# A change to a kernel

A Trainium2 kernel in Tile for eight cores. Each change is traced through the code before it is run; then its result is given, and at the end why.

## The inputs

From the reference program:

~~~python
D_MODEL = 1024
BATCH = 1
SEQ = 256
DEPTH = 2
N_MIXERS = 4
D_FF = 2816
N_MOD = 9
EPS = 1e-6
Q_BLOCK = 128
GRID_W = 64
POOL_WINDOWS = (2, 4, 8, 16)
N_POOL = len(POOL_WINDOWS)
POOL_GROUP = D_MODEL // N_POOL
DIFF_HEADS = 8
DIFF_HEAD_DIM = D_MODEL // DIFF_HEADS // 2
DIFF_V_DIM = 2 * DIFF_HEAD_DIM
ROPE_THETA = 500000.0
ROT_DIM = DIFF_HEAD_DIM // 4
GQA_HEADS = 8
GQA_KV_HEADS = 2
GQA_HEAD_DIM = D_MODEL // GQA_HEADS
GQA_GROUP = GQA_HEADS // GQA_KV_HEADS
GQA_Q_DIM = GQA_HEADS * GQA_HEAD_DIM
GQA_KV_DIM = GQA_KV_HEADS * GQA_HEAD_DIM
AXIAL_THETA = 10000.0
AXIAL_DIM = GQA_HEAD_DIM // 2
CONV_WIDTH = 3
kernel_name = "hybrid_interleaved_adaln_encoder"
_drawn_inputs = setup_float32
def setup_float32(seed: int = 0) -> dict:
    key = jax.random.key(0)
    ks = jax.random.split(key, 24)
    def nrm(k, shape, scale):
        return jax.random.normal(k, shape, jnp.float32) * scale
    D = D_MODEL
    return {
        "x": nrm(ks[0], (BATCH, SEQ, D), 1.0),
        "c": nrm(ks[1], (BATCH, D), 1.0),
        "mod_w": nrm(ks[2], (DEPTH, D, N_MOD * D), 0.5 * D ** -0.5),
        "mod_b": nrm(ks[3], (DEPTH, N_MOD * D), 0.02),
        "norm_g": 1.0 + nrm(ks[4], (DEPTH, 3, D), 0.1),
        "ffn_w_gu": nrm(ks[5], (DEPTH, 2, D, 2 * D_FF), D ** -0.5),
        "ffn_w_down": nrm(ks[6], (DEPTH, 2, D_FF, D), D_FF ** -0.5),
        "pool_w": nrm(ks[7], (N_POOL, POOL_GROUP, POOL_GROUP), POOL_GROUP ** -0.5),
        "pool_scale": 1.0 + nrm(ks[8], (D,), 0.1),
        "diff_w_qkv": nrm(ks[9], (D, 3 * D), D ** -0.5),
        "diff_lambda": nrm(ks[10], (4, DIFF_HEAD_DIM), 0.1),
        "diff_subln_g": 1.0 + nrm(ks[11], (DIFF_V_DIM,), 0.1),
        "diff_w_o": nrm(ks[12], (D, D), D ** -0.5),
        "gqa_w_qkv": nrm(ks[13], (D, GQA_Q_DIM + 2 * GQA_KV_DIM), D ** -0.5),
        "gqa_q_norm_g": 1.0 + nrm(ks[14], (GQA_HEAD_DIM,), 0.1),
        "gqa_k_norm_g": 1.0 + nrm(ks[15], (GQA_HEAD_DIM,), 0.1),
        "gqa_w_o": nrm(ks[16], (D, D), D ** -0.5),
        "conv_w_in": nrm(ks[17], (D, 3 * D), D ** -0.5),
        "conv_w": nrm(ks[18], (CONV_WIDTH, D), CONV_WIDTH ** -0.5),
        "conv_w_out": nrm(ks[19], (D, D), D ** -0.5),
        "final_g": 1.0 + nrm(ks[20], (D,), 0.1),
    }
def setup_float32(seed=0):
    import zlib
    import numpy as np
    out = dict(_drawn_inputs(seed))
    spreads = {}
    factors = {'diff_lambda': 2.956, 'diff_subln_g': 2.836}
    for name, (base, spread) in spreads.items():
        noise = np.random.default_rng([zlib.crc32(name.encode()), seed]).standard_normal(out[name].shape)
        drawn = base * np.exp(spread * noise) if base else spread * noise
        out[name] = __import__('jax').numpy.asarray(drawn.astype(out[name].dtype))
    for name, factor in factors.items():
        out[name] = (out[name] * factor).astype(out[name].dtype)
    return out
def setup_inputs():
    return {k: jnp.asarray(v).astype(jnp.bfloat16) for k, v in setup_float32(0).items()}
~~~

## The kernel

This version passes the check below.

~~~python
import math
import ml_dtypes
import numpy as np
import concourse.bass as bass
from concourse import mybir
F32 = mybir.dt.float32
BF = mybir.dt.bfloat16
I32 = mybir.dt.int32
ACTF = mybir.ActivationFunctionType
OP = mybir.AluOpType
AX = mybir.AxisListType
CORES = ("core_a", "core_b", "hbm")
EPS = 1e-6
FF = 352
LAM_INIT = 0.8 - 0.6 * math.exp(-0.3)
def input_shard_spec():
    return {
        "c": (None, CORES),
        "mod_w": (None, CORES, None),
        "ffn_w_down": (None, None, CORES, None),
        "diff_w_o": (CORES, None),
    }
def _tables():
    ident = np.eye(128, dtype=np.float32)
    rot = np.zeros((128, 128), np.float32)
    for b in (0, 64):
        for d in range(8):
            rot[b + d, b + d + 8] = -1.0
            rot[b + d + 8, b + d] = 1.0
    cb = np.concatenate([ident, rot.T, np.full((128, 128), 1.0 / 1024, np.float32),
                         np.full((128, 128), 1.0 / 128, np.float32), np.zeros((128, 256), np.float32)], axis=1)
    left = np.float32(EPS)
    for k in range(3):
        part = np.float32(ml_dtypes.bfloat16(left))
        cb[k, 512:640] = part
        left = np.float32(left - part)
    cb[0:3, 640:768] = 1.0
    inv = 1.0 / (500000.0 ** (np.arange(0, 16, 2, dtype=np.float64) / 16))
    ang = np.arange(256)[None, :] * inv[:, None]
    cs = np.ones((128, 256), np.float32)
    sn = np.zeros((128, 256), np.float32)
    for b in (0, 64):
        for h in (0, 8):
            cs[b + h:b + h + 8] = np.cos(ang)
            sn[b + h:b + h + 8] = np.sin(ang)
    rope = np.concatenate([cs, sn], axis=1)
    pool = np.zeros((8, 2, 96), np.float32)
    for r in range(8):
        for s in range(2):
            t = 128 * s + 16 * r + np.arange(16)
            for g, w in enumerate((2, 4, 8, 16)):
                cnt = np.clip(t + w // 2, 0, 256) - np.clip(t - w // 2, 0, 256)
                pool[r, s, g * 16:(g + 1) * 16] = 1.0 / cnt
            tw = 128 * s + 16 * r - 8 + np.arange(32)
            pool[r, s, 64:96] = (tw >= 0) & (tw < 256)
    pool = np.repeat(pool.reshape(8, 1, 192), 128, axis=1).reshape(1024, 192)
    return cb.astype(ml_dtypes.bfloat16), rope, np.ascontiguousarray(pool)
def kernel(tc, ins, outs):
    E = mybir.EngineType
    with tc.manual_schedule(engines={E.PE, E.DVE, E.Activation, E.Pool, E.SP}):
        _body(tc, ins, outs)
def _body(tc, ins, outs):
    nc = tc.nc
    v, sc, pe, gp = nc.vector, nc.scalar, nc.tensor, nc.gpsimd
    G = [list(range(8))]
    cb_np, rope_np, pool_np = _tables()
    cb_d = nc.inline_tensor(cb_np, name="cb_tab")
    rope_d = nc.inline_tensor(rope_np, name="rope_tab")
    pool_d = nc.inline_tensor(pool_np, name="pool_tab")
    with (
        tc.sbuf_pool(name="wt", bufs=1) as W,
        tc.sbuf_pool(name="wk", bufs=2) as K,
        tc.psum_pool(name="ps", bufs=3) as PS,
    ):
        def wt(shape, dt, name, tag=None):
            return W.tile(shape, dt, name=name, tag=tag or name)
        def ps_gu(shape=(128, 512), dt=F32):
            return PS.tile(list(shape), dt, name="gu", tag="gu", bufs=5)
        ps_y = ps_gu
        def ps_r(shape=(128, 512), dt=F32):
            return PS.tile(list(shape), dt, name="rd", tag="rd", bufs=1)
        x_sb = wt([128, 2, 1024], BF, "x_sb", "wg11")
        xn = wt([128, 2, 1024], BF, "xn", "wu11")
        xTp = wt([128, 8, 272], BF, "xTp", "wd11")
        h0 = wt([128, 8, 272], BF, "h0", "wqkv")
        c_sb = wt([128, 1], BF, "c_sb")
        lamb = wt([128, 256], BF, "lamb")
        cb = wt([128, 768], BF, "cb")
        tr1 = wt([128, 128], BF, "tr1")
        tr2 = wt([128, 128], BF, "tr2")
        poolt = wt([128, 192], F32, "poolt")
        subg = wt([128, 1], BF, "subg")
        MP = ((0, 16), (16, 32), (48, 24))
        modw = [[None] * 3, [None] * 3]
        wg = [[None, None], [None, None]]
        wu = [[None, None], [None, None]]
        wd = [[None, None], [None, None]]
        late = {}
        def q_mod(l, i):
            b, n = MP[i]
            modw[l][i] = t = wt([128, n * 128], BF, f"modw{l}{i}", f"modw{i}")
            h = n * 64 if n > 16 else n * 128
            for k in range(0, n * 128, h):
                yield h * 128 * 2 / 3.3e5, t[:, k:k + h], ins["mod_w"][l][:, b * 128 + k:b * 128 + k + h]
        def q_gu(l, j, which):
            src = ins["ffn_w_gu"][l][j].rearrange("(c p) f -> p c f", p=128)
            t = (wg, wu)[which]
            t[l][j] = wt([128, 8, FF], BF, f"w{which}{l}{j}", f"w{'gu'[which]}{l}{j}")
            for k in range(0, 8, 4):
                yield 1.1, t[l][j][:, k:k + 4, :], src[:, k:k + 4, bass.ds(pid_s * FF + 2816 * which, FF)]
        def q_d(l, j):
            src = ins["ffn_w_down"][l][j]
            t = wd[l][j] = wt([128, 3, 1024], BF, f"wd{l}{j}")
            yield 1.56, t[:, 0:2, :], src[0:256, :].rearrange("(a p) d -> p a d", p=128)
            yield 0.6, t[0:96, 2, :], src[256:352, :]
        def q_small():
            yield 0.1, tr2[0:72, :], ins["mod_b"][1].rearrange("(b p) -> b p", p=128)
            yield 0.05, tr2[72:80, :], ins["pool_scale"].rearrange("(c p) -> c p", p=128)
            yield 0.05, tr2[80:88, :], ins["final_g"].rearrange("(c p) -> c p", p=128)
            yield 0.3, poolt[:], pool_d[bass.ds(pid_s * 128, 128), :]
            yield 0.2, lamb[:], ins["diff_lambda"].rearrange("a d -> (a d)").partition_broadcast(128)
            yield 0.1, subg[:], ins["diff_subln_g"].rearrange("(p a) -> p a", a=1)
        def q_pool():
            late["pw"] = t = wt([128, 8, 256], BF, "pw")
            yield 1.6, t[:], ins["pool_w"].rearrange("g (k p) e -> p (g k) e", p=128)
        def q_qkv():
            qsrc = ins["diff_w_qkv"].rearrange("(c p) f -> p c f", p=128)
            late["wqkv"] = t = wt([128, 8, 3, 128], BF, "wqkv")
            for i in range(3):
                yield 1.46, t[:, :, i, :], qsrc[:, :, bass.ds(pid_s * 128 + 1024 * i, 128)]
        def q_att():
            late["rope"] = t = wt([128, 512], F32, "rope")
            yield 0.8, t[:], rope_d[:, :]
            late["wo"] = t = wt([128, 1024], BF, "wo")
            yield 0.8, t[:], ins["diff_w_o"][:, :]
        def stream(*gens):
            for key, g in gens:
                for item in g:
                    yield key, item
                done.add(key)
        done = set()
        def pull(gen, budget=1e9, until=None, gate=None):
            while budget > 0 and (until is None or until not in done):
                got = next(gen, None)
                if got is None:
                    break
                _, (cost, o, i) = got
                ld = nc.sync.dma_start(out=o, in_=i)
                budget -= cost
                if gate is not None:
                    tc.add_manual_dep(ld.ins, gate.ins.name,
                                      mybir.DependencyInfo(mybir.DependencyClass.Sync, mybir.DependencyReason.DATA),
                                      reason="the send goes first")
        junk = wt([128, 2], F32, "junk")
        gp.memset(junk[:], 0.0)
        nc.sync.dma_start(out=x_sb[:, 0, :], in_=ins["x"][0][0:128, :])
        sc.dma_start(out=c_sb[:], in_=ins["c"].rearrange("a p -> p a"))
        nc.sync.dma_start(out=x_sb[:, 1, :], in_=ins["x"][0][128:256, :])
        sc.activation(out=junk[:], in_=junk[:], func=ACTF.Silu)
        pull(stream((None, q_mod(0, 0))))
        nc.sync.dma_start(out=cb[:], in_=cb_d[:, :])
        nc.sync.dma_start(out=tr1[0:72, :], in_=ins["mod_b"][0].rearrange("(b p) -> b p", p=128))
        nc.sync.dma_start(out=tr1[72:120, :], in_=ins["norm_g"].rearrange("l n (c p) -> (l n c) p", p=128))
        pid_s = nc.sync.partition_id()
        pid_v = nc.vector.partition_id()
        pull(stream((None, q_gu(0, 0, 1))))
        rest = stream(("gu00", q_gu(0, 0, 0)), ("m01", q_mod(0, 1)), ("wd00", q_d(0, 0)), ("m02", q_mod(0, 2)),
                      ("small", q_small()),
                      ("pw", q_pool()), ("gu01", q_gu(0, 1, 0)), ("gu01", q_gu(0, 1, 1)), ("wd01", q_d(0, 1)),
                      ("m10", q_mod(1, 0)), ("m11", q_mod(1, 1)), ("gu10", q_gu(1, 0, 0)), ("gu10", q_gu(1, 0, 1)),
                      ("wd10", q_d(1, 0)), ("m12", q_mod(1, 2)),
                      ("qkv", q_qkv()), ("att", q_att()), ("gu11", q_gu(1, 1, 0)), ("gu11", q_gu(1, 1, 1)),
                      ("wd11", q_d(1, 1)), ("end", iter(())))
        ident = cb[:, 0:128]
        rotT = cb[:, 128:256]
        ones_d = cb[:, 256:384]
        ones_e = cb[:, 384:512]
        eps3 = cb[0:3, 512:640]
        one3 = cb[0:3, 640:768]
        m_in = [[wt([128, n], F32, f"m_in{l}{i}") for i, (_, n) in enumerate(MP)] for l in range(2)]
        m_out = [[wt([128, 8, n], F32, f"m_out{l}{i}") for i, (_, n) in enumerate(MP)] for l in range(2)]
        rs_w = [32, 16, 16, 16, 16]
        rs_out = [[wt([128, 8, 8, rs_w[i]], BF, f"rs{i}{s}") for s in range(2)] for i in range(5)]
        ag_out = [[wt([128, 8, 8, 16], BF, f"ag{i}{s}") for s in range(2)] for i in range(4)]
        fin_out = [wt([128, 1024], BF, f"fo{s}") for s in range(2)]
        shared = [t[:] for t in fin_out] + [t[:] for a in rs_out + ag_out + m_out for t in a]
        nsem = len(shared)
        with tc.collective(replica_groups=G, shared_outs=shared, sems=nsem) as cc:
            sems = list(cc.sems)
            def send(out, src, last, budget=0.0, until=None, **kw):
                s = sems.pop(0)
                inc = cc.remote_dma_broadcast_einops(out, src, remote_sem=s, **kw)
                pull(rest, budget, until, gate=last)
                cc.wait_inc(s, inc, acquire=[out])
            def gather(out, src, last, budget=0.0):
                send(out, src, last, repeat="R p c w -> S p R c w", budget=budget)
            def scatter(out, src, last, budget=4.6):
                send(out, src, last, rearrange="R p S c w -> S p R c w", budget=budget)
            def need(key):
                pull(rest, until=key)
            def rsqrt(out, m, between=None):
                w = m.shape[-1]
                n = m.shape[0]
                a = K.tile([n, w], F32, name="na_", tag=f"na{n}_{w}")
                v.tensor_scalar(out=out.bitcast(I32), in0=m.bitcast(I32), scalar1=-0.5, scalar2=1594953887.0,
                                op0=OP.mult, op1=OP.add)
                v.tensor_tensor(out=a[:], in0=out, in1=out, op=OP.mult)
                v.tensor_tensor(out=a[:], in0=a[:], in1=m, op=OP.mult)
                if between is not None:
                    between()
                v.scalar_tensor_tensor(out=a[:], in0=a[:], scalar=-2.25330509, in1=a[:], op0=OP.add, op1=OP.mult)
                v.scalar_tensor_tensor(out=out, in0=a[:], scalar=2.28251872, in1=out, op0=OP.add, op1=OP.mult)
            zt = wt([128, 512], BF, "zt")
            v.memset(zt[:], 0.0)
            cact = wt([128, 1], BF, "cact")
            sc.activation(out=cact[:], in_=c_sb[:], func=ACTF.Silu)
            def mod_part(l, i, delay=False, **kw):
                n = MP[i][1]
                p = ps_r()
                for b in range(n):
                    pe.matmul(p[:, b:b + 1], lhsT=modw[l][i][:, b * 128:(b + 1) * 128],
                              rhs=cact[:], start=True, stop=True)
                last = sc.activation(out=m_in[l][i][:], in_=p[:, 0:n], func=ACTF.Copy)
                if delay:
                    return lambda: send(m_out[l][i][:], m_in[l][i][:], last, repeat="R p b -> S p R b", **kw)
                send(m_out[l][i][:], m_in[l][i][:], last, repeat="R p b -> S p R b", **kw)
            mod = [wt([128, 72], F32, f"mod{l}") for l in range(2)]
            def mod_done(l, i):
                b0, n = MP[i]
                v.tensor_reduce(out=mod[l][:, b0:b0 + n], in_=m_out[l][i][:].rearrange("p r b -> p b r"),
                                axis=AX.X, op=OP.add)
                src = pt[l][:, b0:b0 + n]
                v.tensor_tensor(out=mod[l][:, b0:b0 + n], in0=mod[l][:, b0:b0 + n], in1=src, op=OP.add)
                for f, k in ((make_A, 0),) if i == 0 else ((make_G, 0), (make_A, 1)) if i == 1 else ((make_G, 1), (make_A, 2), (make_G, 2)):
                    f(l, k)
            v.memset(xTp[:, :, 0:8], 0.0)
            v.memset(xTp[:, :, 264:272], 0.0)
            v.memset(h0[:, :, 0:8], 0.0)
            v.memset(h0[:, :, 264:272], 0.0)
            ss = wt([128, 2], F32, "ss")
            rst = wt([128, 2], F32, "rst")
            sc.activation(out=xn[:, 0, :], in_=x_sb[:, 0, :], func=ACTF.Square, accum_out=ss[:, 0:1])
            v.scalar_tensor_tensor(out=xn[:, 1, :], in0=x_sb[:, 1, :], scalar=1.0, in1=x_sb[:, 1, :],
                                   op0=OP.mult, op1=OP.mult, accum_out=ss[:, 1:2])
            v.tensor_scalar(out=ss[:], in0=ss[:], scalar1=1.0 / 1024, scalar2=EPS, op0=OP.mult, op1=OP.add)
            rsqrt(rst[:], ss[:])
            for a in range(2):
                v.tensor_scalar(out=xn[:, a, :], in0=x_sb[:, a, :], scalar1=rst[:, a:a + 1], scalar2=None, op0=OP.mult)
            def warm(n, w=512):
                p = ps_gu()
                for _ in range(n):
                    pe.matmul(p[:, 0:w], lhsT=zt[:, 0:128], rhs=zt[:, 0:w], start=True, stop=True)
            warm(12)
            mod_part(0, 0, budget=1e9, until="wd00")
            warm(4)
            pt = [wt([128, n], F32, f"pt{n}") for n in (120, 88)]
            def tabs(t, i, n):
                p = ps_r((128, 1024), BF)
                pe.transpose(p[:, 0:n], t[0:n, :], ident[0:n, 0:n])
                sc.activation(out=pt[i][:], in_=p[:, 0:n], func=ACTF.Copy)
            tabs(tr1, 0, 120)
            xnp = [ps_y((128, 4, 256), BF) for _ in range(2)]
            for a in range(2):
                for c in range(8):
                    pe.transpose(xnp[c // 4][:, c % 4, a * 128:(a + 1) * 128], xn[:, a, c * 128:(c + 1) * 128], ident)
            gT = [[pt[0][:, 72 + (l * 3 + n) * 8:72 + (l * 3 + n) * 8 + 8] for n in range(3)] for l in range(2)]
            pscale = pt[1][:, 72:80]
            fing = pt[1][:, 80:88]
            def blk(l, j):
                return mod[l][:, 8 * j:8 * j + 8]
            A = [[wt([128, 8], F32, f"A{l}{n}") for n in range(3)] for l in range(2)]
            B = [[blk(l, 3 * n) for n in range(3)] for l in range(2)]
            Gt = [[wt([128, 8], F32, f"G{l}{n}") for n in range(3)] for l in range(2)]
            def make_A(l, n):
                v.scalar_tensor_tensor(out=A[l][n][:], in0=blk(l, 3 * n + 1), scalar=1.0, in1=gT[l][n],
                                       op0=OP.add, op1=OP.mult)
            def make_G(l, n):
                g = blk(l, 3 * n + 2)
                if n == 1 and l == 0:
                    v.tensor_tensor(out=Gt[l][n][:], in0=g, in1=pscale, op=OP.mult)
                else:
                    v.tensor_scalar(out=Gt[l][n][:], in0=g, scalar1=0.5 if n != 1 else 1.0, scalar2=None, op0=OP.mult)
            mod_done(0, 0)
            def affine(eng, out, in_, a, b):
                if eng is sc:
                    sc.activation(out=out, in_=in_, func=ACTF.Identity, scale=a, bias=b)
                else:
                    v.tensor_scalar(out=out, in0=in_, scalar1=a, scalar2=b, op0=OP.mult, op1=OP.add)
            for lo, hi in ((0, 136), (136, 256)):
                for c in (0, 4, 1, 5, 2, 6, 3, 7):
                    affine((sc, v)[c // 4], h0[:, c, 8 + lo:8 + hi], xnp[c // 4][:, c % 4, lo:hi],
                           A[0][0][:, c:c + 1], B[0][0][:, c:c + 1])
            xw = [wt([128, 8, 32], BF, f"xw{s}") for s in range(2)]
            def windows():
                for a in range(2):
                    p = ps_y((128, 8, 128), BF)
                    for c in range(8):
                        pe.transpose(p[:, c, :], x_sb[:, a, c * 128:(c + 1) * 128], ident)
                    v.tensor_copy(out=xTp[:, :, 8 + 128 * a:136 + 128 * a], in_=p[:])
                for s in range(2):
                    v.tensor_copy(out=xw[s][:], in_=xTp[:, :, bass.ds(pid_v * 16 + 128 * s, 32)])
            def ffn_gen(hch, n, l, j, ns, i_rs, s, budget=4.6, acts=(0, 2), ahead=0):
                need(f"gu{l}{j}")
                hid = K.tile([128, 3, n], BF, name="hid", tag=f"hid{n}")
                need(f"wd{l}{j}")
                w = 32 if n == 144 else 16
                ys = K.tile([128, 8, 8, w], BF, name="ys", tag="ys")
                ps = {}
                def part(cp, fs, hs=(0, 1)):
                    if cp not in ps:
                        ps[cp] = ps_y()
                    for h in hs:
                        c = 2 * cp + h
                        for f in fs:
                            m = 96 if f == 2 else 128
                            pe.matmul(ps[cp][:, h * n:(h + 1) * n], lhsT=wd[l][j][0:m, f, c * 128:(c + 1) * 128],
                                      rhs=hid[0:m, f, :], start=f == 0, stop=f == 2, skip_group_check=True)
                for f in range(3):
                    m = 96 if f == 2 else 128
                    p = ps_gu()
                    ex = K.tile([128, n], F32, name="ex", tag="ex", bufs=3)
                    for k, wk in ((1, wu[l][j]), (0, wg[l][j])):
                        for c in range(8):
                            pe.matmul(p[0:m, k * n:(k + 1) * n], lhsT=wk[:, c, f * 128:f * 128 + m], rhs=hch(c),
                                      start=c == 0, stop=c == 7)
                        if k == 1:
                            yield
                    sc.activation(out=ex[0:m, :], in_=p[0:m, 0:n], func=ACTF.Silu)
                    if f == 2:
                        for cp in range(ahead):
                            part(cp, (0, 1), (0,))
                    yield
                    v.tensor_tensor(out=hid[0:m, f, :], in0=ex[0:m, :], in1=p[0:m, n:2 * n], op=OP.mult)
                    yield
                for cp in range(4):
                    part(cp, (2,) if cp < ahead else (0, 1, 2), (0,))
                    part(cp, (0, 1, 2), (1,))
                    last = evac(cp in acts, ys, ps[cp], n, cp, Gt[l][ns], w)
                    if cp == 3:
                        scatter(rs_out[i_rs][s][:], ys[:], last, budget)
                    yield
            def evac(act, ys, p, n, cp, gate, w):
                src = p[:, 0:2 * n]
                if act:
                    for h in range(2):
                        c = 2 * cp + h
                        view = bass.AP(src.tensor, src.offset + h * n, [list(src.ap[0]), [16, 8], [1, w]])
                        last = sc.activation(out=ys[:, :, c, :], in_=view, func=ACTF.Copy, scale=gate[:, c:c + 1])
                    return last
                view = bass.AP(src.tensor, src.offset, [list(src.ap[0]), [16, 8], [n, 2], [1, w]])
                g = gate[:, 2 * cp:2 * cp + 2].unsqueeze(1).unsqueeze(3).to_broadcast([128, 8, 2, w])
                return v.tensor_tensor(out=ys[:, :, 2 * cp:2 * cp + 2, :], in0=view, in1=g, op=OP.mult)
            def reduce_psum(rs, w, extra=None, bank=ps_r):
                p = bank((128, 8, w))
                if extra is not None:
                    pe.matmul(p[:], lhsT=ident, rhs=extra, start=True, stop=False)
                for r in range(8):
                    pe.matmul(p[:], lhsT=ident, rhs=rs[:, r, :, :], start=r == 0 and extra is None, stop=r == 7)
                return p
            xps = [PS.tile([128, 8, 16], F32, name=f"xps{s}", tag=f"xps{s}", bufs=1) for s in range(2)]
            def seed(s, x):
                xh = K.tile([128, 8, 16], BF, name="xh", tag="xh")
                xl = K.tile([128, 8, 16], BF, name="xl", tag="xl")
                v.tensor_copy(out=xh[:], in_=x)
                v.tensor_tensor(out=xl[:], in0=x, in1=xh[:], op=OP.subtract)
                pe.matmul(xps[s][:], lhsT=ident, rhs=xh[:], start=True, stop=False)
                pe.matmul(xps[s][:], lhsT=ident, rhs=xl[:], start=False, stop=True)
            def reduce_add(rs, s):
                for r in range(8):
                    pe.matmul(xps[s][:], lhsT=ident, rhs=rs[:, r, :, :], start=False, stop=r == 7,
                              skip_group_check=True)
                return xps[s]
            def bc_c(t, w):
                return t.unsqueeze(2).to_broadcast([128, 8, w])
            hook = [None, None]
            def norm(x, w, a, b, out, sq_act=False):
                sq = K.tile([128, 8, w], BF, name="sq", tag=f"sq{w}")
                if sq_act:
                    sc.activation(out=sq[:], in_=x, func=ACTF.Square)
                else:
                    v.tensor_tensor(out=sq[:], in0=x, in1=x, op=OP.mult)
                xa = K.tile([128, 8, w], F32, name="xa", tag=f"xa{w}")
                v.tensor_tensor(out=xa[:], in0=x, in1=bc_c(a, w), op=OP.mult)
                yield
                p = ps_r((128, w))
                pe.matmul(p[:], lhsT=eps3, rhs=one3[:, 0:w], start=True, stop=False)
                for c in range(8):
                    pe.matmul(p[:], lhsT=ones_d, rhs=sq[:, c, :], start=False, stop=c == 7)
                r = K.tile([128, w], F32, name="rs", tag=f"rs{w}")
                rsqrt(r[:], p[:], lambda: hook[0] and hook[0]())
                yield
                rb = r[:].unsqueeze(1).to_broadcast([128, 8, w])
                if b is None:
                    return v.tensor_tensor(out=out, in0=xa[:], in1=rb, op=OP.mult)
                v.tensor_tensor(out=xa[:], in0=xa[:], in1=rb, op=OP.mult)
                if hook[1] is not None:
                    hook[1]()
                return v.tensor_tensor(out=out, in0=xa[:], in1=b, op=OP.add)
            def norm_gather(x, l, n, i, s, sq_act=False):
                h = K.tile([128, 8, 16], BF, name="hs", tag="hs", bufs=4)
                last = yield from norm(x, 16, A[l][n][:], bc_c(B[l][n], 16), h[:], sq_act)
                gather(ag_out[i][s][:], h[:], last, 6.6 if i == 0 and s == 0 else 0.0)
            def chain(i_rs, s, l, n, i):
                x = reduce_add(rs_out[i_rs][s], s)
                yield from norm_gather(x[:], l, n, i, s, True)
            def final_chain(s):
                x = reduce_add(rs_out[4][s], s)
                sq = K.tile([128, 8, 16], BF, name="sq", tag="sq16")
                sc.activation(out=sq[:], in_=x[:], func=ACTF.Square)
                h = K.tile([128, 8, 16], BF, name="hs", tag="hs", bufs=4)
                v.tensor_tensor(out=h[:], in0=x[:], in1=bc_c(fing, 16), op=OP.mult)
                yield
                pm = ps_r((16, 1))
                pe.matmul(pm[:], lhsT=one3[:, 0:16], rhs=eps3[:, 0:1], start=True, stop=False)
                for c in range(8):
                    pe.matmul(pm[:], lhsT=sq[:, c, :], rhs=ones_d[:, 0:1], start=False, stop=c == 7)
                p0, p1 = ps_gu((16, 4, 128), BF), ps_gu((16, 4, 128), BF)
                for c in range(8):
                    pe.transpose((p0, p1)[c // 4][:, c % 4, :], h[:, c, :], ident)
                r = K.tile([16, 1], F32, name="fr", tag="fr")
                rsqrt(r[:], pm[:])
                yield
                ft = K.tile([16, 8, 128], BF, name="ft", tag="ys")
                sc.activation(out=ft[:, 0:4, :], in_=p0[:], func=ACTF.Copy, scale=r[:])
                last = v.tensor_scalar(out=ft[:, 4:8, :], in0=p1[:], scalar1=r[:], scalar2=None, op0=OP.mult)
                send(fin_out[s][:], ft[:].rearrange("p c d -> p (c d)"), last, repeat="R p f -> S (R p) f")
            pinv = [poolt[:, 96 * s:96 * s + 64].rearrange("p (g t) -> p g t", g=4) for s in range(2)]
            pmask = [poolt[:, 96 * s + 64:96 * s + 96] for s in range(2)]
            def pool_chain(s):
                pw = late["pw"]
                bm = wt([128, 8, 32], F32, f"bm{s}")
                v.tensor_tensor(out=bm[:], in0=bc_c(B[0][1], 32),
                                in1=pmask[s].unsqueeze(1).to_broadcast([128, 8, 32]), op=OP.mult)
                x1 = reduce_psum(rs_out[0][s], 32, xw[s][:], ps_gu)
                h = K.tile([128, 8, 32], F32, name="hw", tag="hw")
                xk = K.tile([128, 8, 16], F32, name="xk", tag="xk")
                g = norm(x1[:], 32, A[0][1][:], bm[:], h[:], sq_act=True)
                next(g)
                sc.activation(out=xk[:], in_=x1[:, :, 8:24], func=ACTF.Copy)
                yield
                yield from g
                t2 = K.tile([128, 8, 32], F32, name="t2", tag="t2")
                t4 = K.tile([128, 6, 32], F32, name="t4", tag="t4")
                t8 = K.tile([128, 4, 32], F32, name="t8", tag="t8")
                t16 = K.tile([128, 2, 16], F32, name="t16", tag="t16")
                v.tensor_tensor(out=t2[:, :, 1:32], in0=h[:, :, 0:31], in1=h[:, :, 1:32], op=OP.add)
                v.tensor_tensor(out=t4[:, :, 2:31], in0=t2[:, 2:8, 1:30], in1=t2[:, 2:8, 3:32], op=OP.add)
                v.tensor_tensor(out=t8[:, :, 4:29], in0=t4[:, 2:6, 2:27], in1=t4[:, 2:6, 6:31], op=OP.add)
                v.tensor_tensor(out=t16[:], in0=t8[:, 2:4, 4:20], in1=t8[:, 2:4, 12:28], op=OP.add)
                d = K.tile([128, 8, 16], F32, name="pd", tag="pd")
                parts = (t2[:, 0:2, 8:24], t4[:, 0:2, 8:24], t8[:, 0:2, 8:24], t16[:])
                for g in range(4):
                    v.tensor_tensor(out=d[:, 2 * g:2 * g + 2, :], in0=parts[g],
                                    in1=pinv[s][:, g, :].unsqueeze(1).to_broadcast([128, 2, 16]), op=OP.mult)
                db = K.tile([128, 8, 16], BF, name="pdb", tag="pdb")
                v.tensor_tensor(out=db[:], in0=d[:], in1=h[:, :, 8:24], op=OP.subtract)
                yield
                p = ps_gu((128, 8, 16))
                for g in range(4):
                    for e in range(2):
                        for k in range(2):
                            pe.matmul(p[:, 2 * g + e, :], lhsT=pw[:, 2 * g + k, e * 128:(e + 1) * 128],
                                      rhs=db[:, 2 * g + k, :], start=k == 0, stop=k == 1)
                x2 = K.tile([128, 8, 16], F32, name="x2", tag="x2")
                v.tensor_tensor(out=x2[:], in0=p[:], in1=bc_c(Gt[0][1][:], 16), op=OP.mult)
                v.tensor_tensor(out=x2[:], in0=x2[:], in1=xk[:], op=OP.add)
                yield from norm_gather(x2[:], 0, 2, 0, s)
                yield
                seed(s, x2[:])
            def hcols(i, s):
                return lambda c: ag_out[i][s][:, :, c, :]
            def run(*order):
                for g in order:
                    next(g, None)
            def pair(f, ch, mid=None, done=None):
                run(f, f, f, f)
                if done is not None:
                    done()
                run(ch, f)
                hook[0] = lambda: run(f)
                run(ch)
                hook[0] = None
                run(f, f)
                later = mid() if mid is not None else None
                hook[1] = lambda: run(f)
                run(ch)
                hook[1] = None
                if later is not None:
                    later()
                for g in (ch, f):
                    for _ in g:
                        pass
            fa = ffn_gen(lambda c: h0[:, c, 0:144], 144, 0, 0, 0, 0, 0, 6.0)
            run(*[fa] * 9)
            mod_part(0, 1, budget=1e9, until="small")
            windows()
            mod_done(0, 1)
            run(*[fa] * 4)
            fb = ffn_gen(lambda c: h0[:, c, 128:272], 144, 0, 0, 0, 0, 1, 4.6, acts=(0, 1, 2, 3))
            run(*[fb] * 9)
            tabs(tr2, 1, 88)
            need("m02")
            mod_part(0, 2)
            need("pw")
            pa = pool_chain(0)
            run(pa, fb, fb, pa, fb, fb, pa)
            mod_done(0, 2)
            pb = pool_chain(1)
            run(pa, pa, pb, pa, pb)
            warm(5)
            run(pb)
            fa = ffn_gen(hcols(0, 0), 128, 0, 1, 2, 1, 0, 2.0)
            run(fa, fa, fa, fa, pb, fa, fa, pb, fa, pb, fa, fa)
            def mods(l, i, delay=True):
                need(f"m{l}{i}")
                return mod_part(l, i, delay)
            mods(1, 0, False)
            run(pa)
            run(*[fa] * 4)
            run(pb)
            mod_done(1, 0)
            pair(ffn_gen(hcols(0, 1), 128, 0, 1, 2, 1, 1, ahead=3), chain(1, 0, 1, 0, 1), lambda: mods(1, 1))
            pair(ffn_gen(hcols(1, 0), 128, 1, 0, 0, 2, 0, ahead=3), chain(1, 1, 1, 0, 1), lambda: mods(1, 2), lambda: mod_done(1, 1))
            lprod = K.tile([128, 2, 64], F32, name="lprod")
            lsum = K.tile([128, 2], F32, name="lsum")
            lexp = K.tile([128, 2], F32, name="lexp")
            nlam = wt([128, 1], F32, "nlam")
            lv = lamb[:].rearrange("p (a b d) -> p a b d", a=2, b=2)
            v.tensor_tensor(out=lprod[:], in0=lv[:, :, 0, :], in1=lv[:, :, 1, :], op=OP.mult)
            v.tensor_reduce(out=lsum[:], in_=lprod[:], axis=AX.X, op=OP.add)
            qz = [wt([128, 2, 128], BF, f"qz{s}") for s in range(2)]
            kz = wt([128, 256], BF, "kz")
            vz = [wt([128, 128], BF, f"vz{s}") for s in range(2)]
            gsub = wt([128, 1], F32, "gsub")
            v.tensor_scalar(out=gsub[:], in0=subg[:], scalar1=1.0 - LAM_INIT, scalar2=None, op0=OP.mult)
            for s in range(2):
                v.memset(qz[s][:], 0.0)
            pair(ffn_gen(hcols(1, 1), 128, 1, 0, 0, 2, 1, ahead=3), chain(2, 0, 1, 1, 2))
            need("att")
            wqkv, rope, wo = late["wqkv"], late["rope"], late["wo"]
            wos = wt([128, 1024], BF, "wos", "wo_s")
            sc.activation(out=lexp[:], in_=lsum[:], func=ACTF.Exp)
            def qkv(s):
                hc = hcols(2, s)
                pk, pq, pv = ps_gu(), ps_y(), ps_gu()
                for i, p in ((1, pk), (0, pq), (2, pv)):
                    if i == 2:
                        yield
                    for c in range(8):
                        pe.matmul(p[:, 0:128], lhsT=wqkv[:, c, i, :], rhs=hc(c), start=c == 0, stop=c == 7)
                    if i == 2:
                        break
                    qk = K.tile([128, 128], BF, name="qk", tag=f"qk{i}")
                    if i == 1:
                        kk = qk
                        v.tensor_copy(out=kk[:], in_=pk[:, 0:128])
                    else:
                        qq = qk
                        sc.activation(out=qq[:], in_=pq[:, 0:128], func=ACTF.Copy, scale=0.125)
                    if i == 0:
                        cs = rope[:, s * 128:s * 128 + 128]
                        sn = rope[:, 256 + s * 128:256 + s * 128 + 128]
                        for src, qside in ((kk, False), (qq, True)):
                            pr = ps_gu((128, 128))
                            pe.matmul(pr[:], lhsT=rotT, rhs=src[:], start=True, stop=True)
                            t1 = K.tile([128, 128], F32, name="qt1", tag="qt1")
                            t2 = K.tile([128, 128], F32, name="qt2", tag="qt2")
                            v.tensor_tensor(out=t1[:], in0=src[:], in1=cs, op=OP.mult)
                            v.tensor_tensor(out=t2[:], in0=pr[:], in1=sn, op=OP.mult)
                            if not qside:
                                v.tensor_tensor(out=kz[:, s * 128:s * 128 + 128], in0=t1[:], in1=t2[:], op=OP.add)
                                yield
                            else:
                                for h in range(2):
                                    q = slice(64 * h, 64 * h + 64)
                                    v.tensor_tensor(out=qz[s][q, h, :], in0=t1[q, :], in1=t2[q, :], op=OP.add)
                vt = K.tile([128, 128], BF, name="vt", tag="vt")
                sc.activation(out=vt[:], in_=pv[:, 0:128], func=ACTF.Copy)
                pvt = ps_y((128, 128), BF)
                pe.transpose(pvt[:], vt[:], ident)
                yield
                sc.activation(out=vz[s][:], in_=pvt[:], func=ACTF.Copy)
            def attend(s):
                p = ps_gu((128, 2, 256))
                for h in range(2):
                    pe.matmul(p[:, h, :], lhsT=qz[s][:, h, :], rhs=kz[:], start=True, stop=True)
                yield
                nm = K.tile([128, 2], F32, name="nm", tag="nm")
                for h in range(2):
                    v.tensor_reduce(out=nm[:, h:h + 1], in_=p[:, h, :], axis=AX.X, op=OP.max, negate=True)
                yield
                P = K.tile([128, 2, 256], BF, name="P", tag="xa32")
                sm = K.tile([128, 2], F32, name="sm", tag="sm")
                for h in range(2):
                    sc.activation(out=P[:, h, :], in_=p[:, h, :], func=ACTF.Exp, bias=nm[:, h:h + 1],
                                  accum_out=sm[:, h:h + 1])
                yield
                rc = K.tile([128, 2], F32, name="rc", tag="rc")
                v.reciprocal(out=rc[:], in_=sm[:])
                dg = K.tile([128, 2, 128], BF, name="dg", tag="dg")
                v.tensor_scalar(out=dg[:, 0, :], in0=ident, scalar1=rc[:, 0:1], scalar2=None, op0=OP.mult)
                v.tensor_scalar(out=dg[:, 1, :], in0=ident, scalar1=rc[:, 1:2], scalar2=nlam[:], op0=OP.mult, op1=OP.mult)
                yield
                pa = ps_gu((128, 2, 128))
                for k in range(2):
                    for h in range(2):
                        pe.matmul(pa[:, k, :], lhsT=P[:, h, k * 128:(k + 1) * 128], rhs=dg[:, h, :], start=h == 0, stop=h == 1)
                aT = K.tile([128, 2, 128], BF, name="aT", tag="aT")
                v.tensor_copy(out=aT[:], in_=pa[:])
                yield
                po = ps_gu((128, 128))
                for k in range(2):
                    pe.matmul(po[:], lhsT=aT[:, k, :], rhs=vz[k][:], start=k == 0, stop=k == 1)
                oq = K.tile([128, 128], F32, name="oq", tag="oq")
                so = K.tile([128, 1], F32, name="so", tag="so")
                sc.activation(out=oq[:], in_=po[:], func=ACTF.Square, accum_out=so[:])
                yield
                ro = K.tile([128, 1], F32, name="ro", tag="ro")
                v.tensor_scalar(out=so[:], in0=so[:], scalar1=1.0 / 128, scalar2=EPS, op0=OP.mult, op1=OP.add)
                rsqrt(ro[:], so[:], lambda: hook[0] and hook[0]())
                on = K.tile([128, 128], BF, name="on", tag="on")
                v.tensor_scalar(out=on[:], in0=po[:], scalar1=ro[:], scalar2=None, op0=OP.mult)
                yield
                pt_ = ps_r((128, 128), BF)
                pe.transpose(pt_[:], on[:], ident)
                onT = K.tile([128, 128], BF, name="onT", tag="onT")
                sc.activation(out=onT[:], in_=pt_[:], func=ACTF.Copy)
                yield
                y = K.tile([128, 8, 8, 16], BF, name="ys", tag="ys")
                for cp in (1, 0, 3, 2):
                    p = (ps_y, ps_gu)[cp % 2]()
                    for h in range(2):
                        c = 2 * cp + h
                        pe.matmul(p[:, h * 128:(h + 1) * 128], lhsT=wos[:, c * 128:(c + 1) * 128], rhs=onT[:], start=True, stop=True)
                    last = evac(cp in (0, 2), y, p, 128, cp, Gt[1][1], 16)
                scatter(rs_out[3][s][:], y[:], last)
            qa = qkv(0)
            run(qa, qa, qa, qa)
            v.tensor_scalar(out=wos[:], in0=wo[:], scalar1=gsub[:], scalar2=None, op0=OP.mult)
            v.tensor_tensor(out=nlam[:], in0=lexp[:, 1:2], in1=lexp[:, 0:1], op=OP.subtract)
            v.tensor_scalar(out=nlam[:], in0=nlam[:], scalar1=-LAM_INIT, scalar2=None, op0=OP.add)
            cb2 = chain(2, 1, 1, 1, 2)
            run(cb2, cb2, cb2, cb2)
            mod_done(1, 2)
            warm(7)
            qb = qkv(1)
            run(qb)
            aa, ab = attend(0), attend(1)
            run(aa, aa, qb, aa, ab, qb, aa, ab, ab, qb, aa, ab, aa)
            hook[0] = lambda: run(ab)
            run(aa)
            hook[0] = None
            run(ab, aa, ab, aa, ab, ab)
            ca = chain(3, 0, 1, 2, 3)
            cb2 = chain(3, 1, 1, 2, 3)
            run(ca)
            sc.activation(out=junk[:], in_=nlam[:].to_broadcast([128, 2]), func=ACTF.Silu)
            run(ca, ca, ca)
            run(*[cb2] * 4)
            fa = ffn_gen(hcols(3, 0), 128, 1, 1, 2, 4, 0, 0.0)
            warm(4)
            for _ in fa:
                pass
            fb = ffn_gen(hcols(3, 1), 128, 1, 1, 2, 4, 1, 0.0)
            fin = final_chain(0)
            run(fb, fb, fb, fb, fb, fb, fin, fb, fin, fb, fin, fb, fb, fb, fb, fb)
            nc.sync.dma_start(out=outs[0][0][0:128, :], in_=fin_out[0][:])
            for _ in final_chain(1):
                pass
            nc.sync.dma_start(out=outs[0][0][128:256, :], in_=fin_out[1][:])
~~~

## The check

Each version is built for the chip and then run in the instruction-level simulator with its race detector on. The run must end, and the outputs must be finite and agree with the reference within bounds. A version can fail by a data race, a semaphore race, a deadlock, NaN or inf, wrong values, a read of memory that it has not written, or a refusal by the build. The simulator fills memory that was never written with NaN and refuses most reads of bytes that still belong to an earlier tile. Tile gives a tile its slot at its first write; tiles of one tag take their slots in the order in which the code first writes them, while other ready work may be reordered; a deadlock over slots is found when the kernel is built.

## Change 1, to the kernel above

~~~diff
--- before.py
+++ after.py
@@ -139,10 +139,14 @@
                     yield key, item
                 done.add(key)
         done = set()
+        held = []
         def pull(gen, budget=1e9, until=None, gate=None):
             while budget > 0 and (until is None or until not in done):
-                got = next(gen, None)
+                got = held.pop() if held else next(gen, None)
                 if got is None:
+                    break
+                if until is not None and until in done:
+                    held.append(got)
                     break
                 _, (cost, o, i) = got
                 ld = nc.sync.dma_start(out=o, in_=i)
@@ -166,9 +170,9 @@
         pull(stream((None, q_gu(0, 0, 1))))
         rest = stream(("gu00", q_gu(0, 0, 0)), ("m01", q_mod(0, 1)), ("wd00", q_d(0, 0)), ("m02", q_mod(0, 2)),
                       ("small", q_small()),
-                      ("pw", q_pool()), ("gu01", q_gu(0, 1, 0)), ("gu01", q_gu(0, 1, 1)), ("wd01", q_d(0, 1)),
-                      ("m10", q_mod(1, 0)), ("m11", q_mod(1, 1)), ("gu10", q_gu(1, 0, 0)), ("gu10", q_gu(1, 0, 1)),
-                      ("wd10", q_d(1, 0)), ("m12", q_mod(1, 2)),
+                      ("pw", q_pool()), ("gu01", q_gu(0, 1, 1)), ("gu01", q_gu(0, 1, 0)),
+                      ("m1", q_mod(1, 0)), ("m1", q_mod(1, 1)), ("wd01", q_d(0, 1)), ("m1", q_mod(1, 2)),
+                      ("gu10", q_gu(1, 0, 1)), ("gu10", q_gu(1, 0, 0)), ("wd10", q_d(1, 0)),
                       ("qkv", q_qkv()), ("att", q_att()), ("gu11", q_gu(1, 1, 0)), ("gu11", q_gu(1, 1, 1)),
                       ("wd11", q_d(1, 1)), ("end", iter(())))
         ident = cb[:, 0:128]
@@ -177,13 +181,15 @@
         ones_e = cb[:, 384:512]
         eps3 = cb[0:3, 512:640]
         one3 = cb[0:3, 640:768]
-        m_in = [[wt([128, n], F32, f"m_in{l}{i}") for i, (_, n) in enumerate(MP)] for l in range(2)]
-        m_out = [[wt([128, 8, n], F32, f"m_out{l}{i}") for i, (_, n) in enumerate(MP)] for l in range(2)]
+        m_in = [[wt([128, n], F32, f"m_in{i}") for i, (_, n) in enumerate(MP)]]
+        m_out = [[wt([128, 8, n], F32, f"m_out{i}") for i, (_, n) in enumerate(MP)]]
+        m_in1 = wt([128, 72], F32, "m_inL")
+        m_out1 = wt([128, 8, 72], F32, "m_outL")
         rs_w = [32, 16, 16, 16, 16]
         rs_out = [[wt([128, 8, 8, rs_w[i]], BF, f"rs{i}{s}") for s in range(2)] for i in range(5)]
         ag_out = [[wt([128, 8, 8, 16], BF, f"ag{i}{s}") for s in range(2)] for i in range(4)]
         fin_out = [wt([128, 1024], BF, f"fo{s}") for s in range(2)]
-        shared = [t[:] for t in fin_out] + [t[:] for a in rs_out + ag_out + m_out for t in a]
+        shared = [t[:] for t in fin_out] + [t[:] for a in rs_out + ag_out + m_out + [[m_out1]] for t in a]
         nsem = len(shared)
         with tc.collective(replica_groups=G, shared_outs=shared, sems=nsem) as cc:
             sems = list(cc.sems)
@@ -214,24 +220,28 @@
             v.memset(zt[:], 0.0)
             cact = wt([128, 1], BF, "cact")
             sc.activation(out=cact[:], in_=c_sb[:], func=ACTF.Silu)
-            def mod_part(l, i, delay=False, **kw):
-                n = MP[i][1]
+            def mod_all(l, parts, m_in, m_out, **kw):
                 p = ps_r()
-                for b in range(n):
-                    pe.matmul(p[:, b:b + 1], lhsT=modw[l][i][:, b * 128:(b + 1) * 128],
-                              rhs=cact[:], start=True, stop=True)
-                last = sc.activation(out=m_in[l][i][:], in_=p[:, 0:n], func=ACTF.Copy)
-                if delay:
-                    return lambda: send(m_out[l][i][:], m_in[l][i][:], last, repeat="R p b -> S p R b", **kw)
-                send(m_out[l][i][:], m_in[l][i][:], last, repeat="R p b -> S p R b", **kw)
+                n = 0
+                for i in parts:
+                    for b in range(MP[i][1]):
+                        pe.matmul(p[:, n:n + 1], lhsT=modw[l][i][:, b * 128:(b + 1) * 128],
+                                  rhs=cact[:], start=True, stop=True)
+                        n += 1
+                last = sc.activation(out=m_in[:], in_=p[:, 0:n], func=ACTF.Copy)
+                send(m_out[:], m_in[:], last, repeat="R p b -> S p R b", **kw)
+            def mod_part(l, i, **kw):
+                mod_all(l, (i,), m_in[l][i], m_out[l][i], **kw)
             mod = [wt([128, 72], F32, f"mod{l}") for l in range(2)]
             def mod_done(l, i):
-                b0, n = MP[i]
-                v.tensor_reduce(out=mod[l][:, b0:b0 + n], in_=m_out[l][i][:].rearrange("p r b -> p b r"),
+                b0, n = MP[i] if l == 0 else (0, 72)
+                mo = m_out[l][i] if l == 0 else m_out1
+                v.tensor_reduce(out=mod[l][:, b0:b0 + n], in_=mo[:].rearrange("p r b -> p b r"),
                                 axis=AX.X, op=OP.add)
                 src = pt[l][:, b0:b0 + n]
                 v.tensor_tensor(out=mod[l][:, b0:b0 + n], in0=mod[l][:, b0:b0 + n], in1=src, op=OP.add)
-                for f, k in ((make_A, 0),) if i == 0 else ((make_G, 0), (make_A, 1)) if i == 1 else ((make_G, 1), (make_A, 2), (make_G, 2)):
+                todo = (((make_A, 0),), ((make_G, 0), (make_A, 1)), ((make_G, 1), (make_A, 2), (make_G, 2)))
+                for f, k in todo[i] if l == 0 else todo[0] + todo[1] + todo[2]:
                     f(l, k)
             v.memset(xTp[:, :, 0:8], 0.0)
             v.memset(xTp[:, :, 264:272], 0.0)
@@ -239,9 +249,13 @@
             v.memset(h0[:, :, 264:272], 0.0)
             ss = wt([128, 2], F32, "ss")
             rst = wt([128, 2], F32, "rst")
-            sc.activation(out=xn[:, 0, :], in_=x_sb[:, 0, :], func=ACTF.Square, accum_out=ss[:, 0:1])
-            v.scalar_tensor_tensor(out=xn[:, 1, :], in0=x_sb[:, 1, :], scalar=1.0, in1=x_sb[:, 1, :],
-                                   op0=OP.mult, op1=OP.mult, accum_out=ss[:, 1:2])
+            sh = wt([128, 2, 2], F32, "sh")
+            for a in range(2):
+                sc.activation(out=xn[:, a, 0:512], in_=x_sb[:, a, 0:512], func=ACTF.Square, accum_out=sh[:, 0, a:a + 1])
+                v.scalar_tensor_tensor(out=xn[:, a, 512:1024], in0=x_sb[:, a, 512:1024], scalar=1.0,
+                                       in1=x_sb[:, a, 512:1024], op0=OP.mult, op1=OP.mult,
+                                       accum_out=sh[:, 1, a:a + 1])
+            v.tensor_tensor(out=ss[:], in0=sh[:, 0, :], in1=sh[:, 1, :], op=OP.add)
             v.tensor_scalar(out=ss[:], in0=ss[:], scalar1=1.0 / 1024, scalar2=EPS, op0=OP.mult, op1=OP.add)
             rsqrt(rst[:], ss[:])
             for a in range(2):
@@ -250,7 +264,7 @@
                 p = ps_gu()
                 for _ in range(n):
                     pe.matmul(p[:, 0:w], lhsT=zt[:, 0:128], rhs=zt[:, 0:w], start=True, stop=True)
-            warm(12)
+            warm(8)
             mod_part(0, 0, budget=1e9, until="wd00")
             warm(4)
             pt = [wt([128, n], F32, f"pt{n}") for n in (120, 88)]
@@ -299,7 +313,7 @@
                     v.tensor_copy(out=xTp[:, :, 8 + 128 * a:136 + 128 * a], in_=p[:])
                 for s in range(2):
                     v.tensor_copy(out=xw[s][:], in_=xTp[:, :, bass.ds(pid_v * 16 + 128 * s, 32)])
-            def ffn_gen(hch, n, l, j, ns, i_rs, s, budget=4.6, acts=(0, 2), ahead=0):
+            def ffn_gen(hch, n, l, j, ns, i_rs, s, budget=4.6, acts=(0, 2), ahead=0, order=tuple(range(8))):
                 need(f"gu{l}{j}")
                 hid = K.tile([128, 3, n], BF, name="hid", tag=f"hid{n}")
                 need(f"wd{l}{j}")
@@ -320,9 +334,9 @@
                     p = ps_gu()
                     ex = K.tile([128, n], F32, name="ex", tag="ex", bufs=3)
                     for k, wk in ((1, wu[l][j]), (0, wg[l][j])):
-                        for c in range(8):
+                        for c in order:
                             pe.matmul(p[0:m, k * n:(k + 1) * n], lhsT=wk[:, c, f * 128:f * 128 + m], rhs=hch(c),
-                                      start=c == 0, stop=c == 7)
+                                      start=c == order[0], stop=c == order[7])
                         if k == 1:
                             yield
                     sc.activation(out=ex[0:m, :], in_=p[0:m, 0:n], func=ACTF.Silu)
@@ -363,6 +377,7 @@
                 xl = K.tile([128, 8, 16], BF, name="xl", tag="xl")
                 v.tensor_copy(out=xh[:], in_=x)
                 v.tensor_tensor(out=xl[:], in0=x, in1=xh[:], op=OP.subtract)
+                yield
                 pe.matmul(xps[s][:], lhsT=ident, rhs=xh[:], start=True, stop=False)
                 pe.matmul(xps[s][:], lhsT=ident, rhs=xl[:], start=False, stop=True)
             def reduce_add(rs, s):
@@ -466,7 +481,7 @@
                 v.tensor_tensor(out=x2[:], in0=x2[:], in1=xk[:], op=OP.add)
                 yield from norm_gather(x2[:], 0, 2, 0, s)
                 yield
-                seed(s, x2[:])
+                yield from seed(s, x2[:])
             def hcols(i, s):
                 return lambda c: ag_out[i][s][:, :, c, :]
             def run(*order):
@@ -490,7 +505,7 @@
                 for g in (ch, f):
                     for _ in g:
                         pass
-            fa = ffn_gen(lambda c: h0[:, c, 0:144], 144, 0, 0, 0, 0, 0, 6.0)
+            fa = ffn_gen(lambda c: h0[:, c, 0:144], 144, 0, 0, 0, 0, 0, 6.0, order=(4, 5, 0, 6, 1, 7, 2, 3))
             run(*[fa] * 9)
             mod_part(0, 1, budget=1e9, until="small")
             windows()
@@ -503,24 +518,24 @@
             mod_part(0, 2)
             need("pw")
             pa = pool_chain(0)
-            run(pa, fb, fb, pa, fb, fb, pa)
+            run(pa, fb, pa, fb, fb, fb)
+            warm(12)
+            run(pa)
             mod_done(0, 2)
             pb = pool_chain(1)
-            run(pa, pa, pb, pa, pb)
-            warm(5)
-            run(pb)
-            fa = ffn_gen(hcols(0, 0), 128, 0, 1, 2, 1, 0, 2.0)
-            run(fa, fa, fa, fa, pb, fa, fa, pb, fa, pb, fa, fa)
-            def mods(l, i, delay=True):
-                need(f"m{l}{i}")
-                return mod_part(l, i, delay)
-            mods(1, 0, False)
-            run(pa)
+            run(pa, pa, pa, pb)
+            warm(4)
+            run(pb, pb, pa)
+            fa = ffn_gen(hcols(0, 0), 128, 0, 1, 2, 1, 0, 0.0)
+            run(*[fa] * 8)
+            run(pb, fa, pb, pb, pb)
             run(*[fa] * 4)
-            run(pb)
+            run(pa, pb)
+            need("m1")
+            mod_all(1, (0, 1, 2), m_in1, m_out1, budget=4.6)
             mod_done(1, 0)
-            pair(ffn_gen(hcols(0, 1), 128, 0, 1, 2, 1, 1, ahead=3), chain(1, 0, 1, 0, 1), lambda: mods(1, 1))
-            pair(ffn_gen(hcols(1, 0), 128, 1, 0, 0, 2, 0, ahead=3), chain(1, 1, 1, 0, 1), lambda: mods(1, 2), lambda: mod_done(1, 1))
+            pair(ffn_gen(hcols(0, 1), 128, 0, 1, 2, 1, 1, ahead=3), chain(1, 0, 1, 0, 1))
+            pair(ffn_gen(hcols(1, 0), 128, 1, 0, 0, 2, 0, ahead=3), chain(1, 1, 1, 0, 1))
             lprod = K.tile([128, 2, 64], F32, name="lprod")
             lsum = K.tile([128, 2], F32, name="lsum")
             lexp = K.tile([128, 2], F32, name="lexp")
@@ -641,7 +656,6 @@
             v.tensor_scalar(out=nlam[:], in0=nlam[:], scalar1=-LAM_INIT, scalar2=None, op0=OP.add)
             cb2 = chain(2, 1, 1, 1, 2)
             run(cb2, cb2, cb2, cb2)
-            mod_done(1, 2)
             warm(7)
             qb = qkv(1)
             run(qb)
~~~

### Trace

1. Hunks in order.
- `pull`: new list `held`; an item drawn after `until` entered `done` is kept, not issued.
- `rest`: layer-1 mod keys become one key `m1`; order is pw, gu01 (u, g), mod10, mod11, wd01, mod12, gu10, wd10, qkv, and the rest.
- `m_in`/`m_out`: one layer each, plus `m_in1` [128,72] and `m_out1` [128,8,72]; `shared` shrinks by two, and `nsem` with it.
- `mod_part` becomes a wrapper of `mod_all`; `mod_done` handles layer 1 in one go.
- Sum of squares is split by column halves through `sh`.
- `warm(12)` becomes `warm(8)`.
- `ffn_gen` gets `order`.
- `seed` becomes a generator with one yield.
- The run schedule of pa, pb, fa, fb is rewritten; `mods` and `mod_done(1, 2)` go.

2. `pull`. `stream` adds the key when its generator ends, that is, on the `next` that yields the following item. In the old code that following item was issued too. Now `if until is not None and until in done: held.append(got); break` keeps it. Is it lost? The next `pull` starts with `held.pop() if held`. A `need` whose key is already done skips the loop and leaves `held` intact. At most one item is held, because each pull pops before it draws. The tile of a held item was made by `wt` inside the generator, but its first write waits for the dma. Nothing is lost.

3. Does a consumer find its weights issued? `need("m1")`: the key `m1` appears three times in `stream`, and `done.add(key)` runs after the first one, q_mod(1,0). So `need("m1")` returns once mod10 is drained. Are mod11 and mod12 issued by then? `mod_all(1, (0, 1, 2), ...)` reads `modw[1][1]` and `modw[1][2]`. An unissued one is None at trace time, or else a tile not yet written. So the pulls up to that line must be counted.

4. The same duplicate key exists for gu01: done after the u half, while g may be pending. `ffn_gen` next does `need("wd01")`, which follows both gu01 parts and mod10, mod11 and wd01 in the queue, so the first `next` of fa for (0,1) pulls through wd01. The gu10 pair is likewise covered by wd10 behind it. gu11 is covered by wd11.

5. Position at `need("m1")`. fa = ffn_gen(hcols(0,0), 128, 0, 1, ...) first runs at `run(*[fa] * 8)`; `need("wd01")` there draws mod10, mod11, wd01 and then the first item of q_mod(1,2), since the key wd01 is added on that draw. That item is held. Drawing it executed `modw[1][2] = t = wt(...)`, so the name exists, but its dma is not issued. MP[2] has n=24, h = 24*64 = 1536, so two items of 1536 columns; cost 1536*256/3.3e5 = 1.19 each.

6. Pulls before `mod_all` include the gather of pool chain 0, `gather(ag_out[i][s][:], h[:], last, 6.6 if i == 0 and s == 0 else 0.0)`. Is the 6.6 gather before or after the fa start? `run(pa, pa, pa, pb)` holds it, so it precedes fa. Counting pa: next 1 runs reduce and the first half of norm to `yield` after xk; next 2 goes in `yield from g` to the yield after rsqrt; next 3 finishes norm, the window sums and db, then yields; next 4 does the matmuls, x2 and norm_gather's first yield; next 5 the rsqrt yield; next 6 the gather and the final `yield`; next 7 seed's first half and its yield; next 8 its matmuls. Calls: two in the fb line, one after warm(12), then three give 6, hence the gather with 6.6 is at the third pa of `run(pa, pa, pa, pb)`.

7. What was queued then? fb scatter of (0,0): budget 4.6, earlier fa 6.0. `need("pw")` draws the first gu01 item and holds it. fb's scatter: fb has 3 yields per f, hence 9 for the loop, then 4 for cp. fb had 9; `run(pa, fb, pa, fb, fb, fb)` gives 13, so cp 3 runs and the scatter pulls 4.6: gu01 items at 1.1 until the budget is at or below 0. 4 items leave 0.2, so a fifth is drawn: q_mod(1,0) whole, cost 16*128*256/3.3e5 = 1.59. Its budget ends negative. fa's earlier scatter with 6.0 was before `need("m02")` and small, with `mod_part(0, 1, budget=1e9, until="small")` already draining to small; that scatter comes after it, at `run(*[fa] * 4)`, so it draws past small: pw first, and more.

8. Redo with that. After `until="small"` the held item is pw (1.6). The fa scatter at 6.0: pw 6.0-1.6 = 4.4, four gu01 items leave 0.0 or slightly above by floating point. The loop stops or takes one more (mod10). Then fb's scatter of 4.6: mod10 1.59 leaves 3.01; mod11 has n=32, h=2048, two items of 1.59: 1.42, then -0.17. Stop. The pool gather at 6.6: wd01 1.56 and 0.6 leave 4.44; mod12 1.19 twice leaves about 2.06; gu10 1.1 leaves 0.96; a further 1.1 ends it. If mod10 was taken earlier, the pull goes further still. So mod10, mod11, wd01 and both mod12 items are issued by the 6.6 pull at the latest.

9. The calls `need("m02")` and `need("pw")` are already done by then and draw nothing. `need("gu01")`/`need("wd01")` at fa are already satisfied by the draw of mod12. So at `need("m1")` everything of mod1 is on the queue, and `modw` writes precede the reads in program order. The suspicion of step 3 closes by these counts.

10. Slot reuse. modw1i shares tag `modw{i}` with modw0i, bufs=1. Write of modw11 at fb's scatter comes after the readers of modw01 in code: `mod_part(0, 1)` ran before. modw02 is read by `mod_part(0, 2)`, after fb's nine nexts; modw12 is issued at the 6.6 gather, later. modw10 follows `mod_part(0, 0)`. Each new dma therefore waits only on earlier instructions. On the SP queue the dmas in front do not wait for anything behind them; the gate `last` of the 6.6 gather's loads is the norm's final add, already traced.

11. Does a held-back queue entry form a cycle? gather 0's gated loads include gu10, own tags. mod11 waits on mod01's matmuls, long issued. The gated loads of fb's scatter wait on fb's `last`, which needs no later load. fa of (0,1) needs wd01, gated on the pool gather, which precedes it. No cycle.

12. `mod_all` for layer 1: 72 columns in one PSUM tile of [128,512], each column its own start/stop; 16+32+24=72 in order matches `(0, 72)` in `mod_done` and `pt[1]` [128,88] columns 0:72. `pt[1]` was written by `tabs(tr2, 1, 88)`. Start flags clear the bank's bits but not data, per the Trainium skill's PSUM page, and no column accumulates. `m_in1`/`m_out1` shapes match the repeat pattern.

13. Send count: fin 2, rs 10, ag 8, mods 3+1 = 24; `nsem` = 2+10+8+3+1 = 24. `[[m_out1]]` iterates correctly. `m_out[l][i]` is indexed only with l=0.
`mod_done(1, 0)` right after the send waits on arrival, and every core reaches that send without needing its result. `make_G`/`make_A` for layer 1 read `mod[1]` and `gT[1]`, both written.

14. `sh` [128,2,2]: four accumulators fill every element, [half, a]. `sh[:, 0, :]` + `sh[:, 1, :]` gives both halves per a. xn halves are scratch, overwritten afterwards. Squares sum over 512+512.

15. `order` (4,5,0,6,1,7,2,3): start on 4, stop on 3, every c once; gate and up groups share a bank but run in sequence, since the k=1 group closes before k=0 starts. `hch(c)` columns are independent.

16. Schedule of pb: 8 nexts needed, seed included. pb count: one, then `run(pb, pb, pa)` makes 3 (and pa 7), then `pb, fa, pb, pb, pb` makes 7 at most: 4, 5, 6, 7. Then `run(pa, pb)`: pa 8, pb 8, both seeds' matmuls done. fa: 8+1+4 = 13, scatter reached; its budget is 0.0. Seeds precede `chain(1, 0)`'s `reduce_add`, so xps is written first. gu tag lifetime: pb's p is consumed before the next yield; x1's ps_gu tile lives from next 1 to xk and xa.

17. The gu pool has 5 slots. Could pa's x1 be held across fb's tiles? Between pa's next 1 and its last read of x1 (xk, at the same next) no fb tile is allocated. fb parts are evacuated within each next. fa's gate/up p spans three nexts; after 8 nexts p of f=2 is still unread by the multiply, then pb's next 4 allocates one; distinct slots suffice. `warm` takes one each and its tile has no reader.

18. K tiles with bufs=2: `hw`, `xk`, `x2`, `t2` one each for pa and pb. `xh`/`xl`: pa and pb, two slots. `sq16`/`xa16`: pa's norm ends at next 6 and pb starts its own after. `hs` has 4. `rd` with one buffer: rsqrt reads p at next 5 fully; pb's next 1 allocates its rd at next 2, after. In `run(pb, pb, pa)` only pb holds rd, freed within its next 2. `mod_all`'s rd comes after all of these. `ys`: fb's (0,0), then fa's: bufs 2, writes wait on earlier sends only.

19. `mod_done(0, 2)` sits after pa's third next; `Gt[0][1]` and `A[0][2]` are first read at pa's next 4. In pa's earlier nexts `A[0][1]` and `B[0][1]` come from `mod_done(0, 1)`. Good.
`Gt[1][1]`, `A[1][2]` and others now come early from `mod_done(1, 0)`, ahead of `chain(2, ...)`.

20. Forecast: the riskiest new access is `mod_all`'s read of `modw[1][1]` and `modw[1][2]` behind a key that is done after its first part; the 6.6 pull of `gather` closes it. Semaphore counts, slots and shapes agree. A pass is expected, with some doubt over slot order.

Verdict before the run: it passes the check (chance of passing: 77 in 100).

### Result

The version passed the check.

## Why change 1 passed

A near version deadlocked:

~~~text
concourse.bass_interp.DeadlockException: Deadlock detected!
Tile m_out1_141 (needed by I-163, InstRemoteDMABroadcastHostgenTriggerAnt from kernel.py::194) is waiting for a slot of tag 'm_out1' (without tag= or offset=, a tile's tag is its name) of pool 'wt' (bufs=1); all of that tag's slots are held by m_out1_138.
If the tiles on a line above must be live at the same time, raise bufs= for their tag or give some of them another tag.
Core 0, ins I-164, InstRegisterAlu from kernel.py::194 deadlocked waiting for instruction I-163, InstRemoteDMABroadcastHostgenTriggerAnt from kernel.py::194 to start in instruction I-164
[cut]
~~~

From that version to this one:

~~~diff
--- before.py
+++ after.py
@@ -184,6 +184,6 @@
         m_in = [[wt([128, n], F32, f"m_in{i}") for i, (_, n) in enumerate(MP)]]
         m_out = [[wt([128, 8, n], F32, f"m_out{i}") for i, (_, n) in enumerate(MP)]]
-        m_in1 = wt([128, 72], F32, "m_in1")
-        m_out1 = wt([128, 8, 72], F32, "m_out1")
+        m_in1 = wt([128, 72], F32, "m_inL")
+        m_out1 = wt([128, 8, 72], F32, "m_outL")
         rs_w = [32, 16, 16, 16, 16]
         rs_out = [[wt([128, 8, 8, rs_w[i]], BF, f"rs{i}{s}") for s in range(2)] for i in range(5)]
~~~

The place most exposed is the name of the joined layer-1 buffer. `wt` passes `tag=tag or name` into pool `W` with `bufs=1`, so a name is a tag with a single slot. The lists now use `f"m_in{i}"` and `f"m_out{i}"`, so their middle entries carry tags `m_in1` and `m_out1`. The joined tiles are bound to variables `m_in1` and `m_out1` but named `"m_inL"` and `"m_outL"`, which keeps them in slots of their own.

The near version used `"m_in1"` and `"m_out1"` there. Its message says `m_out1_141` waits for a slot of tag `m_out1` held by `m_out1_138`. By creation order, 138 is likely the list's `m_out[0][1]` and 141 the joined tile. Both stand in `shared`, so both likely have to be live at once around the collective's sends. The message places I-163 at `kernel.py::194`, the line `with tc.collective(replica_groups=G, shared_outs=shared, sems=nsem) as cc:`. The `m_in1` collision alone was not run.

The rule, one slot per tag and a tag taken from the name, comes from the code and the message. The kernel before the change used `f"m_out{l}{i}"`, six distinct names.

The other exposure, key `m1` entering `done` after its first part, is closed by budgets: the 6.6 pull at the pool gather has issued both halves of `modw[1][2]` before `mod_all(1, (0, 1, 2), ...)`.

On a chip. No chip run of this version is shown, and a pass in the simulator leaves that open.

The trace in hindsight. The forecast was right. Step 8 decided the key `m1` risk: its sums (4.6, 1.59 three times; then 6.6 less 1.56, 0.6, 1.19, 1.19) recount correctly. Steps 12 and 13 checked the joined buffer's shape and the 24 sends but never its tag, so the near version's fault was not weighed.

Step 5 is false in "draws mod10, mod11, wd01 and then the first item of q_mod(1,2)": all were issued by the 6.6 gather, as step 8 shows. Step 4 is false for the same reason in "the first `next` of fa for (0,1) pulls through wd01": by then that call draws nothing. Step 7 is false in "`need("pw")` draws the first gu01 item and holds it": fa's 6.0 scatter had already issued pw and gu01, so that call draws nothing, and fb's 4.6 scatter starts at mod10 or mod11, not at the gu01 items that step 7 counts; steps 8 and 9 correct it.

The result settles step 20's "some doubt over slot order" for the build and simulator.

To carry over. When per-layer buffers are renamed or merged in a pool whose tag defaults to the tile's name and `bufs=1`, expand every formatted name and compare it with the literal names, particularly for buffers listed together as shared collective outputs.
